# A change to a kernel

A Trainium2 kernel in raw Bass. Each change is traced through the code before it is run; then its result is given, and at the end why.

## The inputs

From the reference program:

~~~python
D_MODEL = 1024
BATCH = 1
SEQ = 256
DEPTH = 2
N_MIXERS = 2
DN_HEADS = 8
DN_HEAD_DIM = 128
DN_DIM = DN_HEADS * DN_HEAD_DIM
DN_CONV = 4
DN_CHUNK = 64
DN_IN = 4 * DN_DIM + 2 * DN_HEADS
MB_HEADS = 8
MB_HEAD_DIM = D_MODEL // MB_HEADS
MB_DIM = MB_HEADS * MB_HEAD_DIM
MB_BLOCK = 256
MB_TOPK = 3
MB_QCHUNK = 16
D_FF = 4 * D_MODEL
RMS_EPS = 1e-6
N_DN_LAYERS = (DEPTH + 1) // 2
N_MB_LAYERS = DEPTH // 2
DEPTH_2 = 1
CHUNK = 64
Q_BLOCK = 128
MEM_LEN = 256
HEAD_DIM = 64
BR_W = 512
N_BRANCH = 4
A_HEADS = BR_W // (2 * HEAD_DIM)
F_HEADS = BR_W // HEAD_DIM
CONV_W = BR_W
CONV_K = 31
SC_W = BR_W
SC_K = 3
IN_COLS = 3 * BR_W + (3 * BR_W + F_HEADS) + 2 * CONV_W + 3 * SC_W
X_HEADS = 4
X_HEAD_DIM = 128
X_W = X_HEADS * X_HEAD_DIM
D_FF_2 = 2816
FFN_K = 3
EPS = 1e-6
_drawn_inputs = setup_inputs
def setup_inputs(seed=0):
    out = dict(first_inputs(seed))
    for name, value in second_inputs(seed + 1).items():
        if name != "x":
            out[name + "_2"] = value
    return out
def setup_inputs(seed=0):
    import zlib
    import numpy as np
    out = dict(_drawn_inputs(seed))
    spreads = {}
    factors = {'dn_out_norm_g': 3.51,
     'b_fgt_2': 33.992,
     'lam_q1_2': 7.963,
     'lam_k1_2': 5.698,
     'lam_k2_2': 5.034,
     'diff_norm_2': 2.888,
     'b_glu_2': 8.0,
     'conv_dw_b_2': 4.078,
     'conv_ln_g_2': 2.929,
     'conv_ln_b_2': 8.0,
     'b_gate_2': 8.0,
     'ffn_dw_b_2': 3.634,
     'mlp_norm_g': 2.805}
    for name, (base, spread) in spreads.items():
        noise = np.random.default_rng([zlib.crc32(name.encode()), seed]).standard_normal(out[name].shape)
        drawn = base * np.exp(spread * noise) if base else spread * noise
        out[name] = __import__('jax').numpy.asarray(drawn.astype(out[name].dtype))
    for name, factor in factors.items():
        out[name] = (out[name] * factor).astype(out[name].dtype)
    return out
~~~

## The kernel

This version passes the check below. Parts that the changes do not touch are left out, as marked.

~~~python
from contextlib import ExitStack
import concourse.bass as bass
from concourse import mybir
F32 = mybir.dt.float32
F32R = mybir.dt.float32r
I32 = mybir.dt.int32
ALU = mybir.AluOpType
ACT = mybir.ActivationFunctionType
AX = mybir.AxisListType.X
P = 128
T = 256
NT = T // P
D = 1024
KT = D // P
# ... lines 15 to 19 left out
EPS = 1e-6
class Mark:
    def __init__(self, sem, value, step=0):
        self.sem, self.value, self.step = sem, value, step
# ... lines 24 to 28 left out
        self.sem, self.count = sem, 0
# ... lines 30 to 40 left out
        self.bank, self.n, self.step, self.ps = bank, n, step, bank.ps
        self.filled, self.freed = bank.filled, bank.freed
# ... lines 43 to 47 left out
        self.ps, self.filled, self.freed, self.count = ps, filled, freed, 0
    def use(self):
        self.count += 1
        return Use(self, self.count - 1)
# ... lines 52 to 57 left out
        self.sem, self.n = sem, 0
# ... lines 59 to 67 left out
        self.uba, self.uss, self.squares, self.on_d, self.y = uba, uss, squares, on_d, y
        self.pe_cum, self.dve_cum, self.uc, self.last = pe_cum, dve_cum, uc, last
        self.pe_turn, self.act_copy = pe_turn, act_copy
class Block:
    def __init__(self, U, use=None, dst=None, tokens=False, scale=1.0, uses=None):
        self.U, self.use, self.dst, self.tokens, self.scale, self.uses = U, use, dst, tokens, scale, uses
# ... lines 74 to 82 left out
class Attention:
    def __init__(self, e, scores, max, exp, normalise, turn, turned, values, y_hi, y_lo, diff, ready,
                 squares=None, root=None, scaled=None, turn_y=None):
        self.e, self.diff, self.ready = e, diff, ready
        self.scores, self.turn, self.values, self.turn_y = scores, turn, values, turn_y
        self.exp, self.turned, self.squares, self.y_hi = exp, turned, squares, y_hi
        self.max, self.normalise, self.scaled, self.y_lo = max, normalise, scaled, y_lo
        self.root = root
def build(nc, A, out):
    ctx = ExitStack()
    with ctx:
# ... lines 94 to 100 left out
        xhi = sb("xhi", [P, KT, T], F32R)
        xlo = sb("xlo", [P, KT, T], F32R)
# ... lines 103 to 108 left out
        ident = sb("ident", [P, P])
        ones = sb("ones", [P, P])
# ... lines 111 to 118 left out
        common = sb("common", [P, 9848])
# ... lines 120 to 130 left out
        G, O = banks[:4], banks[4:]
# ... lines 132 to 142 left out
        norm_kinds = [[Signal(sem(f"{kind}_{what}")) for what in ("sums", "means", "roots")]
                      for kind in ("turned", "product", "in_place")]
        xn_ready = Signal(sem("xn_ready"))
        x_hi = Signal(sem("x_hi"))
# ... lines 147 to 191 left out
        def split_hi(act, U, n=0, i=0):
# ... lines 193 to 200 left out
            nc.scalar.activation(whi[:, s, :], raw[:, r, :], ACT.Copy).then_inc(hi_ready, 1)
# ... lines 202 to 215 left out
        def first_split_hi(act, half):
            act.wait_ge(raw_in[0] if half else first_in, 16)
            nc.scalar.activation(whi[:, 0, FIRST[half]], raw[:, 0, FIRST[half]], ACT.Copy)\
# ... lines 219 to 226 left out
        def first_product(pe, use, norm):
            wh, wl = wview(whi, 0, KT), wview(wlo, 0, KT)
            pe.wait_ge(use.freed, use.n)
            for half in range(2):
                tiles = [(f, k) for f in range(2) for k in range(4 * half, 4 * half + 4)]
                for q in (half, 2 + half):
                    pe.wait_ge(norm.hi[q].sem, norm.hi[q].value)
                if half:
                    pe.wait_ge(hi_ready, 1)
                else:
                    pe.wait_ge(first_hi.sem, first_hi.value)
                for f, k in tiles:
                    fs = slice(f * P, (f + 1) * P)
                    ins = pe.matmul(use.ps[:, f * T:(f + 1) * T], wh[:, k, fs], xhi[:, k, :], start=(f == 0 and k == 0),
                                    stop=False, skip_group_check=True)
                    if f == 0 and k == 0:
                        ins.then_inc(unit_begun, 1)
                if half:
                    pe.wait_ge(lo_ready, 1)
                else:
                    pe.wait_ge(first_lo.sem, first_lo.value)
                for f, k in tiles:
                    fs = slice(f * P, (f + 1) * P)
                    pe.matmul(use.ps[:, f * T:(f + 1) * T], wl[:, k, fs], xhi[:, k, :], start=False, stop=False,
                              skip_group_check=True)
                for q in (half, 2 + half):
                    pe.wait_ge(norm.parts[q].freed, norm.parts[q].n + 1)
                for f, k in tiles:
                    fs = slice(f * P, (f + 1) * P)
                    ins = pe.matmul(use.ps[:, f * T:(f + 1) * T], wh[:, k, fs], xlo[:, k, :], start=False,
                                    stop=(f == 1 and k == KT - 1), skip_group_check=True)
            ins.then_inc(use.filled, 1)
        def mm3(pe, o, shi, slo, mhi, mlo, first, last, begins_unit=False):
            ins = pe.matmul(o, shi, mhi, start=first, stop=False, skip_group_check=True)
            if begins_unit:
                ins.then_inc(unit_begun, 1)
            pe.matmul(o, shi, mlo, start=False, stop=False, skip_group_check=True)
            return pe.matmul(o, slo, mhi, start=False, stop=last, skip_group_check=True)
# ... lines 265 to 267 left out
        def narrow_product(pe, use):
            for k in range(KT):
                ins = mm3(pe, use.ps[:, 0:T], smh[:, k, :], sml[:, k, :], xhi[:, k, :], xlo[:, k, :], k == 0,
                          k == KT - 1)
            ins.then_inc(use.filled, 1)
        def narrow_copy(act, use, n):
            act.wait_ge(use.filled, use.n + 1)
            nc.scalar.activation(head_rows[0:n, 0:T], use.ps[0:n, 0:T], ACT.Copy).then_inc(use.freed, 1)
        def narrow_turn(pe, use, turned, n):
            pe.wait_ge(use.freed, use.n + 1)
            if turned.n:
                pe.wait_ge(turned.freed, turned.n)
            for t in range(NT):
                ins = pe.transpose(turned.ps[:, n * t:n * t + n], head_rows[0:n, t * P:(t + 1) * P], ident[0:n, 0:n])
            ins.then_inc(turned.filled, 1)
        def wview(w, s, k):
            return w[:, s, :].rearrange("p (k n) -> p k n", k=k)
        def gemm_features(pe, U, use, ahi, alo, n=0, i=0, kts=KT, wk0=0, begins=True, norm=None):
            s = U % RING
            pe.wait_ge(lo_ready, at_unit(U + 1, n, i))
            if use.n:
                pe.wait_ge(use.freed, use.at(i))
            wh, wl = wview(whi, s, KT), wview(wlo, s, KT)
            order = [(f, k) for f in range(2) for k in range(kts)]
            if norm:
                order = [(f, k) for half in range(2) for f in range(2) for k in range(4 * half, 4 * half + 4)]
            for f, k in order:
                if norm and f == 0 and k % 4 == 0:
                    for use_ in (norm.parts[k // 4], norm.parts[2 + k // 4]):
                        pe.wait_ge(use_.freed, use_.n + 1)
                fs = slice(f * P, (f + 1) * P)
                ins = mm3(pe, use.ps[:, f * T:(f + 1) * T], wh[:, wk0 + k, fs], wl[:, wk0 + k, fs],
                          ahi[:, k, :], alo[:, k, :], f == 0 and k == 0,
                          f == 1 and k == kts - 1, begins and f == 0 and k == 0)
            ins.then_inc(use.filled, 1)
        def features_part(pe, U, use, ahi, alo, first, last):
            s = U % RING
            if first == 0:
                pe.wait_ge(lo_ready, U + 1)
                if use.n:
                    pe.wait_ge(use.freed, use.n)
            wh, wl = wview(whi, s, KT), wview(wlo, s, KT)
            for n in range(first, last):
                f, k = n // KT, n % KT
                fs = slice(f * P, (f + 1) * P)
                ins = mm3(pe, use.ps[:, f * T:(f + 1) * T], wh[:, k, fs], wl[:, k, fs], ahi[:, k, :], alo[:, k, :],
                          n == 0, n == 2 * KT - 1, n == 0)
            if last == 2 * KT:
                ins.then_inc(use.filled, 1)
# ... lines 317 to 329 left out
        def gemm_rows(pe, U, uses, ahi, alo, first=False, last=False, n=0, i=0):
# ... lines 331 to 347 left out
        def gemm_rows_by_tile(pe, Us, uses, operands, ready, first=False, between=None, late=None):
# ... lines 349 to 408 left out
        stage_rows = common[:, 6144:6656].rearrange("p (g n) -> p g n", g=4)
# ... lines 410 to 420 left out
        trio = [common[:, 1536 * p_:1536 * (p_ + 1)] for p_ in range(2)]
        lanes = [common[:, 3072 + 384 * x:3072 + 384 * (x + 1)] for x in range(4)]
        conv_u = common[:, 4608:4608 + 4 * 286].rearrange("p (f t) -> p f t", f=4)
        conv_y = common[:, 5752:5752 + 1024].rearrange("p (f t) -> p f t", f=4)
        diag_f = common[:, 6776:6776 + 1024].rearrange("p (b t) -> p b t", b=8)
        xk = common[:, 7800:7800 + 1024].rearrange("p (f t) -> p f t", f=4)
        xv = common[:, 8824:8824 + 1024].rearrange("p (t n) -> p t n", t=2)
        norm_x = common[:, 0:2048].rearrange("p (t n) -> p t n", t=2)
        hid_r = common[:, 2048:3072].rearrange("p (b n) -> p b n", b=2)
        hid_q = common[:, 3072:4096].rearrange("p (b n) -> p b n", b=2)
# ... lines 431 to 438 left out
        def load_gain(pool, g, units=0):
            if g < len(gains):
                if units:
                    pool.wait_ge(lo_ready, gain_units[g - 2] + units)
# ... lines 443 to 461 left out
        def dve_mean_square(dve, r, t):
            c = r.c + t
            dve.wait_ge(r.ss[2 * t + 1].sem, r.ss[2 * t + 1].value)
            nc.vector.tensor_scalar(nms[:, c:c + 1], nss[:, 2 * c:2 * c + 1], nss[:, 2 * c + 1:2 * c + 2], EPS,
# ... lines 466 to 472 left out
        def transposed_norm(src, g_ap, src_ready, dst_hi, dst_lo, spread=None):
# ... lines 474 to 496 left out
            def pe_tile(pe, t):
                for k in range(2):
# ... lines 499 to 502 left out
                    for j in range(4):
                        ins = pe.transpose(uses[q].ps[:, j * P:(j + 1) * P],
                                           norm_x[:, t, (4 * k + j) * P:(4 * k + j + 1) * P], ident[:, :])
# ... lines 506 to 514 left out
            def act_part(act, q):
                act.wait_ge(uses[q].filled, uses[q].n + 1)
                nc.scalar.activation(part(dst_hi, q), ps4(q), ACT.Copy).then_inc(hi[q].sem, 1)
# ... lines 518 to 541 left out
        def add_normed_rows(uses, g_ap):
# ... lines 543 to 546 left out
            def act_tile(act, t):
                for k in range(2):
                    use = uses[2 * t + k]
                    act.wait_ge(use.filled, use.n + 1)
                    act_squares(act, r, t, k, use.ps[:, :],
                                common[:, 2048 + 512 * (2 * t + k):2560 + 512 * (2 * t + k)])
# ... lines 553 to 603 left out
        def act_hand_over(act, norm, last, kv=None):
# ... lines 605 to 615 left out
        def dve_hand_over(dve, add, norm, last, kv=None):
# ... lines 617 to 625 left out
        def keep_clocked(pe, use, n):
            if use.n:
                pe.wait_ge(use.freed, use.n)
            for _ in range(n):
                pe.matmul(use.ps[:, 0:P], ident[:, :], ones[:, :], start=True, stop=True, skip_group_check=True)
        def pe_hand_over(pe, norm, kv=None, spare=0, ahead=0):
# ... lines 632 to 662 left out
        def pool_tiles(pool, *chain, units=6):
# ... lines 664 to 666 left out
            for n in chain:
                load_gain(pool, n.g + 2, units)
        def mlp(up, down, norm):
# ... lines 670 to 684 left out
            acc = [b.use() for b in O]
# ... lines 686 to 702 left out
            def pe_f(pe):
                gemm_features(pe, a0, ua[0], xhi, xlo, norm=norm)
                gemm_features(pe, a1, ua[1], xhi, xlo)
                pe.wait_ge(lo_s[0].sem, lo_s[0].value)
                gemm_rows(pe, d0, acc, hhi[:, 0], hlo[:, 0], first=True)
                with pe.Fori(0, loop) as i:
                    gemm_features(pe, L[0], ul[0], xhi, xlo, 4, i)
                    pe.wait_ge(hid_lo.sem, lo_s[1].value + 2 * i)
                    gemm_rows(pe, L[1], acc, hhi[:, 1], hlo[:, 1], n=4, i=i)
                    gemm_features(pe, L[2], ul[1], xhi, xlo, 4, i)
                    pe.wait_ge(lo_l[0].sem, lo_l[0].at(i))
                    gemm_rows(pe, L[3], acc, hhi[:, 0], hlo[:, 0], n=4, i=i)
                gemm_features(pe, ta, ut[0], xhi, xlo)
                pe.wait_ge(hid_lo.sem, lo_s[1].value + 2 * loop)
                gemm_rows(pe, td, acc, hhi[:, 1], hlo[:, 1])
                gemm_features(pe, tb, ut[1], xhi, xlo)
# ... lines 719 to 747 left out
        HN = 8
        qkv = extra[:, 96:96 + 6144].rearrange("p (f t) -> p f t", f=24)
        zt = common[:, 0:2048].rearrange("p (f t) -> p f t", f=8)
        sq = common[:, 2048:6144].rearrange("p (f t) -> p f t", f=16)
        def chains_of(flat_):
            return [flat_[:, 512 * c:512 * c + 512].rearrange("p (h n) -> p h n", h=4) for c in range(4)]
        yb = chains_of(common[:, 2048:4096])
        xi = chains_of(common[:, 4096:6144])
        bm = chains_of(common[:, 6144:8192])
        dk = [common[:, 8192 + 512 * p_:8704 + 512 * p_].rearrange("p (h n) -> p h n", h=4) for p_ in range(2)]
        xt = [v.rearrange("p (h n) -> p h n", h=4) for v in (common[:, 9216:9728], dn_x[:, :])] + dk
# ... lines 759 to 767 left out
        yt = [common[:, 6144 + 1024 * g:7168 + 1024 * g] for g in range(2)]
# ... lines 769 to 779 left out
        nbk, nbek, kdec = (sm[:, 208 + 16 * j:224 + 16 * j].rearrange("p (t n) -> p t n", t=2) for j in range(3))
        sso, fo = (smo[:, 16 * j:16 * j + 16].rearrange("p (t n) -> p t n", t=2) for j in range(2))
        msn = smo[:, 32:64]
        def deltanet_in(norm):
            W = A["dn_w_in"][0]
            units = [unit(features(W, 256 * u)) for u in range(12)]
# ... lines 786 to 814 stand in the diff
                    if u == 0:
                        constants.pe(pe)
                        pe.wait_ge(sm_lo.sem, sm_lo.value)
                        narrow_product(pe, una)
# ... lines 819 to 834 stand in the diff
                                                     ACT.Silu).then_inc(silus[u].sem, 1)
            def act_square(act, u):
                act.wait_ge(silus[u].sem, silus[u].value)
                s2 = slice(2 * u, 2 * u + 2)
                nc.scalar.activation(sq[:, s2, :], qkv[:, s2, :], ACT.Square).then_inc(squares[u].sem, 1)
# ... lines 840 to 845 stand in the diff
                        finish_unit(act, u - 1)
                    act.wait_ge(uses[u].filled, uses[u].n + 1)
                    for f in range(2):
                        ft = 2 * u + f
                        ins = nc.scalar.activation(qkv[:, ft, :], uses[u].ps[:, f * T:(f + 1) * T], ACT.Copy,
                                                   scale=convw[:, 3, ft:ft + 1])
# ... lines 852 to 861 left out
                    elif u == 6:
                        act.wait_ge(u_d.sem, u_d.value)
                        nc.scalar.activation(tmp[4], tmp[3], ACT.Ln).then_inc(l1.sem, 1)
                    if u >= 8:
# ... lines 866 to 868 left out
                        for hd in range(4):
                            n = 4 * (c // 2) + hd
                            ins = nc.scalar.activation(dgu[c][:, hd, :], upper[:, :], ACT.Copy,
# ... lines 872 to 876 left out
            def dve_scalars(dve, u):
# ... lines 878 to 885 left out
                elif u == 5:
# ... lines 887 to 895 left out
                elif u == 7:
                    dve.wait_ge(l1.sem, l1.value)
                    link(dve, nc.vector.tensor_tensor(tmp[1], tmp[1], tmp[4], ALU.add))
                    dve.wait_ge(al.sem, al.value)
                    link(dve, nc.vector.tensor_tensor(tmp[1], tmp[1], bc3(alog, 2), ALU.mult))
                    nc.vector.tensor_scalar(gg, tmp[1], -1.0, None, ALU.mult).then_inc(g_d.sem, 1)
                elif u == 9:
                    dve.wait_ge(ugc.filled, ugc.n + 1)
# ... lines 904 to 915 stand in the diff
                    dve.wait_ge(first_tap[u].sem, first_tap[u].value)
                    for j in (2, 1, 0):
                        for f in range(2):
                            ft = 2 * u + f
                            sh = 3 - j
                            if j < 2:
# ... lines 922 to 925 left out
                            if j == 0 and f == 1:
                                ins.then_inc(uses[u].freed, 1)
                            else:
                                ins.then_inc(dve_self.sem, dve_self.add(1))
                    dve_scalars(dve, u)
# ... lines 931 to 941 stand in the diff
            act.wait_ge(b.use.filled, b.use.n + 1)
            nc.scalar.activation(zt[:, 2 * j:2 * j + 2, :], two(b.use.ps[:, :]), func).then_inc(b.use.freed, 1)
        def deltanet_chains(proj):
            B = G + O
            una, ugc, roots, gates_spread = proj.uc
# ... lines 947 to 991 left out
            def four(pe, use, lhs, rhs):
                free(pe, use)
                for hd in range(4):
                    ins = pe.matmul(blk(use, hd), lhs(hd), rhs(hd), start=(hd == 0), stop=(hd == 3),
                                    skip_group_check=True)
                ins.then_inc(use.filled, 1)
            def turn_four(pe, use, src):
                free(pe, use)
                for hd in range(4):
                    ins = pe.transpose(blk(use, hd), src(hd), ident[:, :])
# ... lines 1002 to 1006 left out
            def four_blocks(pe, use, lhs, rhs):
                free(pe, use)
                for hd in range(4):
                    for b, rows in enumerate(HALF_ROWS):
                        ins = pe.matmul(sub(use, hd, rows), lhs(hd, b, rows), rhs(hd, b, rows), start=(hd == 0),
                                        stop=(hd == 3), skip_group_check=True)
                ins.then_inc(use.filled, 1)
            def turn_blocks(pe, use, src):
                free(pe, use)
                for hd in range(4):
                    for rows in HALF_ROWS:
                        ins = pe.matmul(sub(use, hd, rows), src(hd, rows), ident[rows, rows], start=(hd == 0),
                                        stop=(hd == 3), skip_group_check=True)
                ins.then_inc(use.filled, 1)
            def pe_z(pe, j, a, b):
                features_part(pe, z[j].U, z[j].use, xhi, xlo, a, b)
# ... lines 1023 to 1032 left out
            def pe_keys(pe, c):
                pe.wait_ge(keys_spread[c].sem, keys_spread[c].value)
                free(pe, uRB[c])
                pe.matmul(uRB[c].ps[:, :], ones[:, :], flat(dgb[c]), start=True, stop=True).then_inc(uRB[c].filled, 1)
            def pe_turn_first(pe, c):
                pe.wait_ge(b_done[c].sem, b_done[c].value)
                turn_blocks(pe, uT[c], lambda hd, rows: xt[c][rows, hd, 0:64])
            def pe_setup(pe):
                pe_decays(pe, 0)
                pe_decays(pe, 1)
# ... lines 1043 to 1049 stand in the diff
                pe_keys(pe, 0)
                pe_decays(pe, 3)
                pe_z(pe, 0, 4, 7)
                pe_keys(pe, 1)
                pe_gram(pe, 2)
# ... lines 1055 to 1069 left out
            def pe_levels(pe):
# ... lines 1071 to 1084 left out
                for c in range(4):
# ... lines 1086 to 1088 left out
                    for hd in range(4):
                        ins = pe.matmul(sub(use, hd, second), bm[c][first, hd, second], xi_[c][first, hd, :],
                                        start=(hd == 0), stop=(hd == 3), skip_group_check=True)
                    ins.then_inc(use.filled, 1)
                for c in range(4):
# ... lines 1094 to 1097 left out
                    for hd in range(4):
                        ins = pe.matmul(sub(use, hd, first), yb_[c][second, hd, :], xt[c][second, hd, second],
                                        start=(hd == 0), stop=(hd == 3), skip_group_check=True)
                    ins.then_inc(use.filled, 1)
            def pe_output(pe):
# ... lines 1103 to 1133 left out
                for g in range(2):
                    pe_z(pe, 3, 10 * g, 10 + 6 * g)
                    for pr in range(2):
                        pe.wait_ge(on_d[g][pr].sem, on_d[g][pr].value)
                        free(pe, uY[g][pr])
                        for e in range(2):
                            for t in range(NT):
                                ins = pe.transpose(uY[g][pr].ps[:, e * T + t * P:e * T + (t + 1) * P],
                                                   on[g][t][:, 2 * pr + e, :], ident[:, :])
# ... lines 1143 to 1152 left out
            def act_keys(act, c):
                g, t = CH[c]
                act.wait_ge(nbk_d.sem, nbk_d.value)
                for hd in range(4):
                    n = 4 * g + hd
                    ins = nc.scalar.activation(dgb[c][:, hd, :], ident[:, :], ACT.Copy, scale=nbk[:, t, n:n + 1])
                ins.then_inc(keys_spread[c].sem, 1)
            def act_ident(act, c):
                act.wait_ge(uG[c].freed, uG[c].n + 1)
                nc.scalar.activation(xt[c][:, :, 0:64], bc3(block_ident, 4), ACT.Copy).then_inc(ident_in[c].sem, 1)
            def act_turned(act, c, use):
                act.wait_ge(use.filled, use.n + 1)
                nc.scalar.activation(flat(xi_[c]), use.ps[:, 0:256], ACT.Copy).then_inc(use.freed, 1)
            def act_move_block(act, c):
                rows = HALF_ROWS[1]
                nc.scalar.activation(xt[c][rows, :, rows], xt[c][rows, :, 0:64], ACT.Copy).then_inc(moved[c].sem, 1)
            def act_clear_block(act, c):
                rows = HALF_ROWS[1]
                act.wait_ge(moved[c].sem, moved[c].value)
                nc.scalar.activation(xt[c][rows, :, 0:64], bc3(ident[rows, 0:64], 4), ACT.Copy)\
                    .then_inc(cleared[c].sem, 1)
            def act_setup(act):
# ... lines 1175 to 1187 left out
                act_z(act, z[0], 0, ACT.Copy)
# ... lines 1189 to 1191 left out
                act_z(act, z[1], 1, ACT.Copy)
                act_turned(act, 3, uT[3])
            def act_levels(act):
                for s in range(6):
                    for c in range(4):
# ... lines 1197 to 1199 left out
                        nc.scalar.activation(flat(yb_[c])[rows], use.ps[rows, 0:256], ACT.Copy).then_inc(use.freed, 1)
                    if s < 2:
                        split_hi(act, z[s].U)
                    elif s == 2:
# ... lines 1204 to 1206 left out
                        proj.act_copy(act)
# ... lines 1208 to 1214 left out
            def act_copy(act, dst, use):
                act.wait_ge(use.filled, use.n + 1)
                nc.scalar.activation(flat(dst), use.ps[:, :], ACT.Copy).then_inc(use.freed, 1)
# ... lines 1218 to 1223 left out
            def act_output(act):
                act.wait_ge(kdec_d.sem, kdec_d.value)
                act.wait_ge(rq_d.sem, rq_d.value)
                for g in range(2):
                    act.wait_ge(uK[g].filled, uK[g].n + 1)
                    for hd in range(4):
                        n = 4 * g + hd
                        ins = nc.scalar.activation(kd[g][:, hd, :], blk(uK[g], hd), ACT.Copy,
                                                   scale=kdec[:, 0, n:n + 1])
                    ins.then_inc(uK[g].freed, 1)
                for g in range(2):
                    act_copy(act, uu[g][0], uU0[g])
                for g in range(2):
                    act_copy(act, st[g], uS[g])
                    act_copy(act, on[g][0], uO0[g])
                act.wait_ge(uO0[0].freed, uO0[0].n + 1)
                act_output_squares(act, 0, 0)
                for g in range(2):
                    act_copy(act, uu[g][1], uU1[g])
# ... lines 1243 to 1249 left out
                for g in range(2):
                    for pr in range(2):
                        act.wait_ge(uY[g][pr].freed, uY[g][pr].n + 1)
                        nc.scalar.activation(parts[g][pr][0], ytmp(g, pr), ACT.Copy).then_inc(y_hi[g][pr].sem, 1)
# ... lines 1254 to 1260 left out
            parts = [[(hhi[:, pr], hlo[:, pr]) for pr in range(2)],
                     [(xhi[:, 2 * pr:2 * pr + 2, :], xlo[:, 2 * pr:2 * pr + 2, :]) for pr in range(2)]]
# ... lines 1263 to 1295 left out
                for rows in HALF_ROWS:
                    ins = nc.vector.copy_predicated(xt[c][rows, :, 0:64], bc3(levels[rows, 0, :].bitcast(I32), 4),
                                                    bm[c][rows, :, rows])
                ins.then_inc(b_done[c].sem, 1)
            def dve_setup(dve):
                dve_scales(dve)
# ... lines 1302 to 1308 stand in the diff
                dve_first(dve, 2)
                dve_first(dve, 3)
                dve_decays(dve)
                dve.wait_ge(kl_a.sem, kl_a.value)
                nc.vector.tensor_tensor(kdec[:, 0, :], kdec[:, 0, :], rk[:, 0, :], ALU.mult).then_inc(kdec_d.sem, 1)
# ... lines 1314 to 1335 left out
            def dve_output(dve):
# ... lines 1337 to 1357 left out
                for g in range(2):
                    hs = slice(4 * g, 4 * g + 4)
                    dve.wait_ge(o_ss[g].sem, o_ss[g].value)
                    nc.vector.tensor_scalar(fo[:, :, hs], sso[:, :, hs], 1.0 / 128, EPS, ALU.mult, ALU.add)\
# ... lines 1362 to 1375 left out
                for n in range(5):
                    if n < 4:
# ... lines 1378 to 1380 left out
                        elif n == 2:
# ... lines 1382 to 1407 left out
            return Part(pe=pe_f, act=act_f, dve=dve_f, pool=pool_f, on_d=on_d[0], y=y_lo, parts=parts[0] + parts[1],
                        pe_turn=pool_first)
        def rows_gemm(W, operands, ready, inner=None):
            n_units = len(operands)
            us = [unit(rows(W, 256 * k)) for k in range(n_units)]
            acc = [b.use() for b in O]
# ... lines 1414 to 1422 left out
            def act_f(act):
                for k, u in enumerate(us[:-1]):
# ... lines 1425 to 1427 left out
                    elif inner and k == 1:
                        inner.act_parts(act)
            def dve_f(dve):
                for k, u in enumerate(us[:-1]):
# ... lines 1432 to 1434 left out
                    elif inner and k == 1:
# ... lines 1436 to 1441 left out
        def block_product(pe, b, ahi=xhi, alo=xlo, norm=None):
            if b.tokens:
                gemm_tokens(pe, b.U, b.use, ahi, alo)
            else:
                gemm_features(pe, b.U, b.use, ahi, alo, norm=norm)
        def block_copy(act, b):
            act.wait_ge(b.use.filled, b.use.n + 1)
            nc.scalar.activation(b.dst, b.use.ps[:, :], ACT.Copy, scale=b.scale).then_inc(b.use.freed, 1)
# ... lines 1450 to 1458 left out
        def attend(e, q_use, k_use, v_use, q, k, v, n_lane, kind, slopes=None, ydst=None,
                   extra_scores=None, full=False, vbanks=None, lbuf=None, scale=1.0, banks=O):
# ... lines 1461 to 1475 left out
            def pe_scores(pe):
                pe.wait_ge(q_use.freed, q_use.n + 1)
                pe.wait_ge(k_use.freed, k_use.n + 1)
                for x in range(n_lane):
                    if us[x].n:
                        pe.wait_ge(us[x].freed, us[x].n)
                    for t, (a_, b_) in enumerate(segs):
                        last = extra_scores is None
                        ins = pe.matmul(us[x].ps[:, a_:b_], q(x, t), k(x, 256 if full or t else 128),
                                        start=last or t == 0, stop=last, skip_group_check=True)
# ... lines 1486 to 1558 left out
            def pe_turn(pe):
                for x in t_lanes:
                    pe.wait_ge(p_done[x // per].sem, p_done[x // per].value)
                    if ut[x].n:
                        pe.wait_ge(ut[x].freed, ut[x].n)
                    for _, _, a_, b_ in blocks:
                        ins = pe.transpose(ut[x].ps[:, b_:b_ + P], buf[x][:, a_:a_ + P], ident[:, :])
                    ins.then_inc(ut[x].filled, 1)
            def act_turn(act):
                for x in t_lanes:
                    act.wait_ge(ut[x].filled, ut[x].n + 1)
                    nc.scalar.activation(buf[x], ut[x].ps[:, 0:W_], ACT.Copy).then_inc(ut[x].freed, 1)
            def pe_values(pe):
                if v_use:
                    pe.wait_ge(v_use.freed, v_use.n + 1)
                for n, x in enumerate(t_lanes):
                    pe.wait_ge(ut[x].freed, ut[x].n + 1)
                    if kind == "diff":
# ... lines 1577 to 1579 left out
                        pe.matmul(u.ps[:, 0:P], buf[x][:, 0:P], v(n, 0), start=True, stop=True,
                                  skip_group_check=True)
                        pe.matmul(u.ps[:, P:2 * P], buf[x][:, P:2 * P], v(n, 0), start=True, stop=False,
                                  skip_group_check=True)
                        pe.matmul(u.ps[:, P:2 * P], buf[x][:, 2 * P:3 * P], v(n, 1), start=False,
                                         stop=True, skip_group_check=True).then_inc(u.filled, 1)
# ... lines 1586 to 1592 left out
                    elif full:
# ... lines 1594 to 1603 left out
                    pe.matmul(o[:, 0:256], v(x, 0), buf[x][:, 0:256], start=True, stop=False,
                              skip_group_check=True)
                    if full:
                        ins = pe.matmul(o[:, 0:256], v(x, 1), buf[x][:, 256:512], start=False, stop=True,
                                        skip_group_check=True)
                    else:
                        ins = pe.matmul(o[:, P:2 * P], v(x, 1), buf[x][:, 256:384], start=False, stop=True,
                                        skip_group_check=True)
# ... lines 1612 to 1614 left out
            if kind != "diff":
                def act_y(act):
                    for n, u in enumerate(uv):
                        act.wait_ge(u.filled, u.n + 1)
                        nc.scalar.activation(ydst(0, n), u.ps[:, 0:w], ACT.Copy).then_inc(y_hi[n].sem, 1)
# ... lines 1620 to 1624 left out
                return Attention(e=e, scores=pe_scores, max=dve_max, exp=act_exp, normalise=dve_scale, turn=pe_turn,
                            turned=act_turn, values=pe_values, y_hi=act_y, y_lo=dve_y,
# ... lines 1627 to 1639 left out
            def pool_rt(pool):
                pool.wait_ge(o_ss.sem, o_ss.value)
                nc.gpsimd.tensor_scalar(msa, msa, 1.0 / P, EPS, ALU.mult, ALU.add)\
# ... lines 1643 to 1653 left out
            def pe_on(pe):
# ... lines 1655 to 1657 left out
                for n in range(2):
                    for t in range(NT):
                        ins = pe.transpose(uy.ps[:, n * T + t * P:n * T + (t + 1) * P],
                                           head_rows[:, n * T + t * P:n * T + (t + 1) * P],
                                               ident[:, :])
                ins.then_inc(uy.filled, 1)
            def act_y2(act):
                act.wait_ge(uy.filled, uy.n + 1)
                nc.scalar.activation(ydst(0, 0), uy.ps[:, :], ACT.Copy, scale=diff_g8).then_inc(y_hi[0].sem, 1)
                nc.scalar.activation(mx[:, 44:45], ra[:, 0:1], ACT.Copy).then_inc(y_hi[1].sem, 1)
# ... lines 1668 to 1671 left out
            return Attention(e=e, scores=pe_scores, max=dve_max, exp=act_exp, normalise=dve_scale, turn=pe_turn,
                        turned=act_turn, values=pe_values, squares=act_ss, root=pool_rt, scaled=dve_on,
                        turn_y=pe_on, y_hi=act_y2, y_lo=dve_y2, diff=True, ready=[uy.done])
        def attention_pe(pe, a, e):
            if e == a.e:
                a.scores(pe)
            elif e == a.e + 2:
                a.turn(pe)
            elif e == a.e + 3:
                a.values(pe)
            elif e == a.e + 4 and a.diff:
                a.turn_y(pe)
        def attention_act_early(act, a, e):
            if e == a.e + 3:
                a.turned(act)
            elif e == a.e + 4:
                (a.squares if a.diff else a.y_hi)(act)
            elif e == a.e + 5 and a.diff:
# ... lines 1690 to 1693 left out
        def attention_dve(dve, a, e):
            if e == a.e + 1:
                a.max(dve)
            elif e == a.e + 2:
                a.normalise(dve)
            elif e == a.e + 4:
                (a.scaled if a.diff else a.y_lo)(dve)
            elif e == a.e + 5 and a.diff:
# ... lines 1702 to 1710 left out
        def moba(norm, WO):
            W = A["mb_w_in"][0]
# ... lines 1713 to 1719 left out
            heads = []
            for n in range(4):
                qu, ku, vu = (b.use for b in blocks[3 * n:3 * n + 3])
                heads.append(attend(
# ... lines 1724 to 1729 left out
                    lbuf=lanes, banks=G if n == 3 else O))
            acc = [b.use() for b in O]
            ready = [a.ready for a in heads]
            last = heads[3]
            def pe_f(pe):
                for e in range(12):
                    block_product(pe, blocks[e], norm=None if e else norm)
                    for a in heads:
# ... lines 1738 to 1744 left out
            def act_f(act):
                for e in range(12):
                    for a in heads:
                        attention_act_early(act, a, e)
                    split_hi(act, blocks[e].U)
                    for a in heads:
                        attention_act_late(act, a, e)
                    block_copy(act, blocks[e])
                heads[2].y_hi(act)
                split_hi(act, us[0])
                last.exp(act)
                last.turned(act)
# ... lines 1757 to 1759 left out
            def dve_f(dve):
                for e in range(12):
                    for a in heads:
                        attention_dve(dve, a, e)
                    split_lo(dve, blocks[e].U)
                heads[2].y_lo(dve)
# ... lines 1766 to 1775 left out
        def forget_gates(norm):
            un, ug, uc = O[0].use(), O[0].use(), O[1].use()
# ... lines 1778 to 1786 left out
            def pe_turn(pe):
                narrow_turn(pe, un, ug, 8)
            def act_copy(act):
                narrow_copy(act, un, 8)
            def pe_cum(pe):
# ... lines 1792 to 1794 left out
                pe.matmul(uc.ps[:, 0:8], upper[:, :], lf[:, 0:8], start=True, stop=True, skip_group_check=True)
                pe.matmul(uc.ps[:, 8:16], ones[:, :], lf[:, 0:8], start=True, stop=False, skip_group_check=True)
                pe.matmul(uc.ps[:, 8:16], upper[:, :], lf[:, 8:16], start=False, stop=True,
                                  skip_group_check=True).then_inc(uc.filled, 1)
# ... lines 1799 to 1833 left out
            def dve_cum(dve):
                dve.wait_ge(uc.filled, uc.n + 1)
                nc.vector.tensor_copy(c_col, uc.ps[:, 0:16]).then_inc(uc.freed, 1)
            return Part(pe=pe_f, act=act_f, dve=dve_f, pe_cum=pe_cum, dve_cum=dve_cum, uc=uc, pe_turn=pe_turn,
                        act_copy=act_copy)
        def block2(norm, gates0):
            W = A["w_in_2"][0]
# ... lines 1841 to 1851 left out
            sgc = common[:, 0:1024]
            for j in range(4):
                S.append(block_of(W, C0 + 256 * j, bank()))
            sx, sbb = common[:, 1536:2560], common[:, 6776:7800]
            su = common[:, 2560:2560 + 4 * 258].rearrange("p (f t) -> p f t", f=4)
# ... lines 1857 to 1890 left out
            def act_short_hi(act):
                act.wait_ge(ys_d.sem, ys_d.value)
                nc.scalar.activation(bhi[:, 12:16, :].rearrange("p f t -> p (f t)"), sbb, ACT.Copy)\
# ... lines 1894 to 1963 left out
            heads, acc, gate_uses, ln = [], [], {}, []
# ... lines 1965 to 2037 left out
            def pe_var(pe):
# ... lines 2039 to 2041 left out
                for t in range(NT):
                    for f in range(4):
                        ins = pe.matmul(uvv.ps[:, t:t + 1], sqv[:, f, t * P:(t + 1) * P], ones[:, 0:1],
                                        start=(t == 0 and f == 0), stop=(t == 1 and f == 3),
                                        skip_group_check=True)
# ... lines 2047 to 2060 left out
            def pe_spread(pe):
# ... lines 2062 to 2064 left out
                pe.matmul(ur.ps[:, 0:T], ones[:, :], roots, start=True, stop=True).then_inc(ur.filled, 1)
# ... lines 2066 to 2070 left out
            def act_silu(act):
# ... lines 2072 to 2077 left out
                nc.scalar.activation(bhi[:, 8:12, :], conv_y, ACT.Copy).then_inc(s_a.sem, 1)
# ... lines 2079 to 2235 left out
        def memory_block(j, norm):
# ... lines 2237 to 2241 left out
            def act_f(act):
                act.wait_ge(b.use.filled, b.use.n + 1)
                dst = xk[:, 2 * j:2 * j + 2, :] if j < 2 else xv[:, :, 256 * (j - 2):256 * (j - 1)]
                nc.scalar.activation(dst, two(b.use.ps[:, :]), ACT.Copy).then_inc(b.use.freed, 1)
            return Part(pe=pe_f, act=act_f, last=b.use, y=b.U)
        def cross_attention(norm, kv):
            W = A["w_xq_2"][0]
# ... lines 2249 to 2277 left out
        def conv_mlp(norm):
            W, WD = A["w_up_2"][0], A["w_down_2"][0]
# ... lines 2280 to 2392 left out
            def act_last(act):
# ... lines 2394 to 2399 left out
                for f in range(2):
                    act.wait_ge(z_pr[f].sem, z_pr[f].value)
                    nc.scalar.activation(hhi[:, z.p, f, :], z_part(prod[z.p], f), ACT.Copy).then_inc(z_hi[f].sem, 1)
# ... lines 2403 to 2485 left out
        def narrow(n, loaded, hi_m, lo_m):
            def act_f(act):
                act.wait_ge(loaded, 16)
                act.wait_ge(narrow_padded, 1)
                nc.scalar.activation(smh[:, :, 0:n], smr[:, :, 0:n], ACT.Copy).then_inc(hi_m.sem, 1)
# ... lines 2491 to 2495 left out
        def turned_constants():
# ... lines 2497 to 2504 left out
            def act_f(act):
# ... lines 2506 to 2508 left out
                nc.scalar.activation(fc[:, 3 * P:3 * P + g_rows[3]], use.ps[:, 3 * P:3 * P + g_rows[3]],
                                     ACT.Copy).then_inc(use.freed, 1)
# ... lines 2511 to 2827 left out
~~~

## The check

Each version is built for the chip and then run in the instruction-level simulator with its race detector on. The run must end, and the outputs must be finite and agree with the reference within bounds. A version can fail by a data race, a semaphore race, a deadlock, NaN or inf, wrong values, a read of memory that it has not written, or a refusal by the build. The simulator fills memory that was never written with NaN and refuses most reads of bytes that still belong to an earlier tile.

## Change 1, to the kernel above

~~~diff
--- before.py
+++ after.py
@@ -786,29 +786,39 @@
             uses = [G[u % 4].use() for u in range(12)]
             una, uba = O[0].use(), O[0].use()
             ugc = O[2].use()
-            uss = {x: O[3].use() for x in (1, 0)}
+            uss = {1: O[3].use(), 0: O[1].use()}
+            ust = {1: O[3].use(), 0: O[1].use()}
+            sum_rows = [common[:, 512 * x:512 * x + 512] for x in range(2)]
             first_tap, silus = a2d.many(12), Signal(sem("dn_silu")).many(12)
             squares = Signal(sem("dn_square")).many(8)
             al, e1, e2, l1 = Signal(sem("dn_scalar_act")).many(4)
             z_d, u_d, g_d = Signal(sem("dn_scalar_dve")).many(3)
             roots = dict(zip((1, 0), Signal(sem("dn_root")).many(2)))
             gates_spread = Signal(sem("dn_gates_spread")).many(4)
-            def pe_square_sum(pe, x, n):
-                if n == 0 and uss[x].n:
-                    pe.wait_ge(uss[x].freed, uss[x].n)
-                t, hd = n // HN, n % HN
-                return pe.matmul(uss[x].ps[:, n:n + 1], sq[:, 8 * x + hd, t * P:(t + 1) * P], ones[:, 0:1],
-                                 start=(n == 0), stop=(n == 15), skip_group_check=True)
+            def pe_square_sums(pe, x):
+                use = uss[x]
+                if use.n:
+                    pe.wait_ge(use.freed, use.n)
+                pe.wait_ge(squares[4 * x + 3].sem, squares[4 * x + 3].value)
+                for j in range(2):
+                    for c in range(4):
+                        ins = pe.matmul(use.ps[32 * c:32 * c + 32, T * j:T * j + T], ones[:, 0:32],
+                                        sq[:, 8 * x + 2 * c + j, :], start=(j == 0), stop=(j == 1),
+                                        skip_group_check=True)
+                ins.then_inc(use.filled, 1)
+            def act_square_sums(act, x):
+                act.wait_ge(uss[x].filled, uss[x].n + 1)
+                nc.scalar.activation(sum_rows[x], uss[x].ps[:, :], ACT.Copy).then_inc(uss[x].freed, 1)
+            def pe_turn_sums(pe, x):
+                pe.wait_ge(uss[x].freed, uss[x].n + 1)
+                if ust[x].n:
+                    pe.wait_ge(ust[x].freed, ust[x].n)
+                for n in range(4):
+                    ins = pe.transpose(ust[x].ps[:, n * P:n * P + P], sum_rows[x][:, n * P:n * P + P], ident[:, :])
+                ins.then_inc(ust[x].filled, 1)
             def pe_in(pe):
                 for u in range(12):
-                    if u == 10:
-                        for n in range(16):
-                            features_part(pe, units[u], uses[u], xhi, xlo, n, n + 1)
-                            if n == 0:
-                                pe.wait_ge(squares[7].sem, squares[7].value)
-                            ins = pe_square_sum(pe, 1, n)
-                        ins.then_inc(uss[1].filled, 1)
-                    elif u == 0:
+                    if u == 0:
                         first_product(pe, uses[0], norm)
                     else:
                         gemm_features(pe, units[u], uses[u], xhi, xlo)
@@ -819,16 +829,18 @@
                     elif u == 2:
                         narrow_turn(pe, una, uba, 16)
                     elif u == 9:
+                        pe_square_sums(pe, 1)
                         pe.wait_ge(tables_built, 1)
                         pe.wait_ge(g_d.sem, g_d.value)
                         pe.matmul(ugc.ps[:, 0:16], upper[:, :], sm[:, 48:64], start=True, stop=True,
                                   skip_group_check=True)
                         pe.matmul(ugc.ps[:, 16:24], ones[:, :], sm[:, 48:56], start=False, stop=True,
                                   skip_group_check=True).then_inc(ugc.filled, 1)
-            def pe_query_sums(pe):
-                for n in range(16):
-                    ins = pe_square_sum(pe, 0, n)
-                ins.then_inc(uss[0].filled, 1)
+                    elif u == 10:
+                        pe_turn_sums(pe, 1)
+                        pe_square_sums(pe, 0)
+                    elif u == 11:
+                        pe_turn_sums(pe, 0)
             def finish_unit(act, u):
                 act.wait_ge(uses[u].freed, uses[u].n + 1)
                 nc.scalar.activation(qkv[:, 2 * u:2 * u + 2, :], qkv[:, 2 * u:2 * u + 2, :],
@@ -840,6 +852,8 @@
             def act_in(act):
                 for u in range(12):
                     split_hi(act, units[u])
+                    if u >= 10:
+                        act_square_sums(act, 11 - u)
                     if u == 1:
                         narrow_copy(act, una, 16)
                     if u:
@@ -904,12 +918,15 @@
                     link(dve, nc.vector.tensor_copy(gcum, ugc.ps[:, 0:16].rearrange("p (t n) -> p t n", t=2)))
                     nc.vector.tensor_tensor(kdec[:, 0, :], ugc.ps[:, 16:24], gcum[:, 0, :], ALU.subtract)\
                         .then_inc(ugc.freed, 1)
-                elif u == 10:
-                    dve_square_means(dve, 1)
+                elif u >= 10:
+                    dve_square_means(dve, 11 - u)
             def dve_square_means(dve, x):
-                dve.wait_ge(uss[x].filled, uss[x].n + 1)
-                nc.vector.tensor_scalar(msn[:, 16 * x:16 * x + 16], uss[x].ps[:, 0:16], EPS, None, ALU.add)\
-                    .then_inc(uss[x].freed, 1)
+                dve.wait_ge(ust[x].filled, ust[x].n + 1)
+                turned = ust[x].ps[:, :].rearrange("p (j t c r) -> p j t c r", j=2, t=NT, c=4)
+                heads = msn[:, 16 * x:16 * x + 16].rearrange("p (t c j) -> p j t c", t=NT, c=4)
+                for j in range(2):
+                    ins = nc.vector.tensor_scalar(heads[:, j], turned[:, j, :, :, 0], EPS, None, ALU.add)
+                ins.then_inc(ust[x].freed, 1)
             def dve_in(dve):
                 for u in range(12):
                     split_lo(dve, units[u])
@@ -931,11 +948,10 @@
             def pool_in(pool):
                 for x in (1, 0):
                     cs = slice(16 * x, 16 * x + 16)
-                    pool.wait_ge(uss[x].freed, uss[x].n + 1)
+                    pool.wait_ge(ust[x].freed, ust[x].n + 1)
                     nc.gpsimd.tensor_tensor(rsq[:, cs], msn[:, cs], mhalf[:, 0:16], ALU.pow).then_inc(roots[x].sem, 1)
             return Part(pe=pe_in, act=act_in, dve=dve_in, pool=pool_in, uc=(una, ugc, roots, gates_spread),
-                        pe_turn=pe_query_sums, act_copy=lambda act: finish_unit(act, 11),
-                        dve_cum=lambda dve: dve_square_means(dve, 0))
+                        act_copy=lambda act: finish_unit(act, 11))
         def z_block(j, bank):
             return block_of(A["dn_w_in"][0], 3 * D + 256 * j, bank)
         def act_z(act, b, j, func):
@@ -1043,7 +1059,6 @@
                 pe_gram(pe, 0)
                 pe_cross(pe, 0)
                 pe_gram(pe, 1)
-                proj.pe_turn(pe)
                 pe_cross(pe, 1)
                 pe_decays(pe, 2)
                 pe_z(pe, 0, 0, 4)
@@ -1302,7 +1317,6 @@
                 dve_matrices(dve, 0)
                 dve_matrices(dve, 1)
                 dve_first(dve, 0)
-                proj.dve_cum(dve)
                 dve_first(dve, 1)
                 dve_matrices(dve, 2)
                 dve_matrices(dve, 3)
~~~

### Trace

1. Hunks in order.
- Uses: `uss[0]` moves from `O[3]` to `O[1]`. New `ust` takes one use each of `O[3]` and `O[1]`. New `sum_rows` is `common[:, 0:512]` for x=0 and `common[:, 512:1024]` for x=1.
- `pe_square_sum` becomes `pe_square_sums` (ones stationary, M=32, N=256), `act_square_sums` (PSUM to `sum_rows`) and `pe_turn_sums` (four transposes).
- `pe_in`: unit 10 loses its interleaving; sums(1) at 9, turn(1) and sums(0) at 10, turn(0) at 11. `pe_query_sums` goes.
- `act_in`: `act_square_sums(act, 11 - u)` after `split_hi` for u=10, 11.
- `dve_scalars`: `u >= 10`; `dve_square_means` reads the turned layout with two instructions.
- `pool_in` waits on `ust[x].freed`. The Part loses `pe_turn` and `dve_cum`.
- `pe_setup` and `dve_setup` drop their calls.

2. Matmul shapes. Output `use.ps[32 * c:32 * c + 32, T * j:T * j + T]` is 32 partitions by 256 columns. Stationary `ones[:, 0:32]` is K=128, M=32; moving `sq[:, 8 * x + 2 * c + j, :]` is 128 by 256. The output starts at 0, 32, 64 or 96, which the Trainium skill's TensorE page gives as the legal column positions. All operands start at SBUF partition 0, so there is one row tile, and different column tiles may share a bank.

3. Do the start flags destroy sums? The order is j=0 with c=0..3, all `start=True`, then j=1 with c=0..3, `start=False`. The skill's PSUM page says a first matmul clears written bits over the bank in the quadrants it writes. For c=2, j=0, quadrant 2 is cleared and columns 0:256 are written. Its j=1 matmul meets clear bits in columns 256:512 and overwrites. Even a wider clear would do no harm, because nothing accumulates onto an earlier result. All 128 by 512 words are written before `act_square_sums` reads `uss[x].ps[:, :]`.

4. Index mapping. Row 32c+r, column 256j+128t+token holds the sum for head 2c+j. Transpose n reads columns 128n..128n+127, so n=2j+t, and writes column 128n+32c+r on partition token. The rearrangement `(j t c r)` with sizes 2, 2, 4, 32 covers 512 and matches. The destination `(t c j)` has index 8t+2c+j, that is 8t+hd, the old `n = t*8 + hd`. Sample: x=1, t=1, head 5 means c=2, j=1; the source column is 256+128+64=448, the destination 16+8+5=29. The old code put n=13 at 16+13=29. The values agree. Both sides of each DVE instruction are [128, 2, 4], with one PSUM input and fp32 output to SBUF, which is legal.

5. Bank counting on `O[3]`: let `uss[1].n` = a, so `ust[1].n` = a+1. PE fills a, ACT waits filled >= a+1 and frees; PE waits freed >= a+1, transposes and fills a+2; DVE waits filled >= a+2 and frees a+2; Pool waits freed >= a+2. On `O[1]` with b the chain is identical. ACT and DVE both increment `freed`, but the DVE increment follows PE's wait on ACT's, so the order is fixed. The constants' bank and the creation point of its use are left out; whether it shares `O[1]` in another order cannot be read.

6. Deadlock at u=9? PE finishes `gemm_features` of unit 9, then waits on `squares[7]`. That needs `silus[7]`, from `finish_unit(7)` in ACT iteration 8, which needs `uses[7].freed` from DVE iteration 7. None needs `ugc`. The exact line calling `act_square` is left out. If it stands in iteration 8 or 9, ACT can reach it, since units 8 and 9 are already filled. PE then waits for `g_d` (DVE u=7) and fills `ugc` for DVE u=9.

7. u=10: ACT runs `split_hi(10)`, then waits `uss[1].filled`, issued at PE's u=9. DVE finishes u=9 and runs `split_lo(10)`; PE's gemm 10 gets its `lo_ready` from an earlier `split_lo`. PE then waits `uss[1].freed`, already coming from ACT, turns, and does sums(0) after `squares[3]`. DVE's u=10 taps wait for `first_tap[10]`, which needs only gemm 10, then for `ust[1].filled`. No wait points back.

8. u=11: ACT runs `split_hi(11)`, then waits `uss[0].filled`, issued at the end of PE's u=10, which needs neither ACT 11 nor DVE 11. PE gemm 11 gets its `lo_ready` from an earlier `split_lo`, and DVE 10's last wait is met by turn(1). Then turn(0) follows and DVE 11 gets its sums. `uses[10].freed` is given before `dve_scalars(10)`, so `finish_unit(10)` is free too. The whole chain advances.

9. Does `sum_rows` collide inside `common`? `norm_x` is `common[:, 0:2048]`, read by PE transposes before unit 0. ACT writes `sum_rows[1]` after `uss[1].filled`, which a later PE matmul raises, and matmuls complete in program order. `sq` starts at 2048. `zt` covers 0:2048, and `act_z(act, z[0], 0, ...)` writes 0:512 only after `b.use.filled` of z[0], a PE matmul later than turn(0). z[1] covers 512:1024 in the same way. `dgu`, written by ACT from u=8, has its address among left-out lines; a placement in 0:1024 would be clobbered, but no printed line puts it there.

10. Is `ones` ready? Previously the first sums came at u=10, behind `pe.wait_ge(tables_built, 1)` at u=9. Now `pe_square_sums(pe, 1)` stands in front of that wait and reads `ones[:, 0:32]`. Should `ones` be written by the instructions behind `tables_built`, this read would be unordered unless `squares[7]` carries the order. The builder lines are left out. The same wait must also cover `upper`, so its presence does not show that `ones` is late. `ident`, declared beside `ones`, is read from the norm's transposes onward. This stays open, with no printed line making it a fault.

11. Removed pieces. `proj.pe_turn(pe)` and `proj.dve_cum(dve)` both go together with their Part fields, and no unpaired wait on `uss[0]` remains in print. `roots[0]` is now raised earlier, by Pool, after the DVE frees `ust[0]`. The chains' next use of `O[1]` waits for that free, which DVE 11 gives. `unit_begun` for unit 10 still rises once, through `begins` in `gemm_features`, where `n == 0` did it before.

12. Two DVE writes to `msn` with the increment on the second: the DVE queue is strict FIFO and the two write disjoint columns. Pool waits on the second's completion, and the first precedes it in the same pipeline. The PSUM reads of both are likewise finished before the bank is reused.

13. Weighing: layout, written bits, counts and the wait graph all close. The riskiest new access is the early read of `ones` ahead of `tables_built`, closed only by unseen set-up; a data race there would be the first alternative. The riskiest printed access is `sum_rows` under `zt`, closed by `act.wait_ge(b.use.filled, b.use.n + 1)`. The forecast is a pass.

Verdict before the run: it passes the check (chance of passing: 73 in 100).

### Result

The version passed the check.

## Why change 1 passed

A near version failed with a data race:

~~~text
RaceCondition: Single-core race (core 0)
READ(xhi) without proper synchronization with prior op WRITE(xhi) which is Activation instruction #12, but this READ is only synchronized with Activation instructions through #11.
Prior Instruction I-548 : ACT Activation wait:S[filled3]>=1 out=[dt.float32r@xhi_set+1152:[[2048, 128], [256, 4], [1, 128]]] in=[dt.float32@bank3_set:[[512, 128], [1, 512]], 0, 1, 0] func=ActivationFunctionType.Copy  update:S[x_hi]++1
[cut]
~~~

From that version to this one:

~~~diff
--- before.py
+++ after.py
@@ -819,5 +819,8 @@
             def pe_in(pe):
                 for u in range(12):
-                    gemm_features(pe, units[u], uses[u], xhi, xlo)
+                    if u == 0:
+                        first_product(pe, uses[0], norm)
+                    else:
+                        gemm_features(pe, units[u], uses[u], xhi, xlo)
                     if u == 0:
                         constants.pe(pe)
~~~

The place is the `u == 0` dispatch in `pe_in`. This change turns `elif u == 0:` into `if u == 0:` when it removes the interleaved unit 10. Here `first_product(pe, uses[0], norm)` stays behind that test.

Inside it, `pe.wait_ge(norm.hi[q].sem, norm.hi[q].value)` covers parts 0 and 2 before `k` 0 to 3, and parts 1 and 3 before `k` 4 to 7. `pe.wait_ge(norm.parts[q].freed, norm.parts[q].n + 1)` stands before the `xlo` matmuls.

The near version sent unit 0 through `gemm_features(pe, units[u], uses[u], xhi, xlo)`. There `norm` is `None`, so neither kind of norm wait is issued. Its message names I-548, an ACT copy into `xhi` that raises `x_hi`. Its offset 1152 is 4·256 + 128, so it writes `k` 4 to 7 of the second token tile, part 3. The read is ordered only through Activation #11, and this write is #12. The cut message does not name the reader; it is likely the unit-0 matmul on `xhi[:, 4, :]`.

The rule that a read needs synchronization covering the write comes from the message. The missing wait is in the code.

The new sums hold because `filled` and `freed` alternate over PE, ACT, PE, DVE and Pool, and because the `(j t c r)` view matches the layout that the transposes write.

On a chip. No chip run of this version is shown, and a pass in the simulator leaves that open.

The trace in hindsight. The forecast was right. Steps 4 to 8 carry it: layout, counts and the wait graph of the sums.

The trace never tested the rewritten `u == 0` branch, where the near version broke.

Step 7 is false in "`first_tap[10]`, which needs only gemm 10". The ACT queue must first pass `act_square_sums(act, 1)`, which waits for `uss[1].filled`. PE raises that at its u=9, so there is still no cycle.

Step 6 rested on the unprinted call of `act_square`, steps 9 and 10 on the unprinted place of `dgu` and the set-up of `ones`, and step 5 on the constants' bank. The pass settles these doubts for the simulator only.

To carry over. When a change rewrites the branches of a loop that picks a special first unit, check that the first trip still reaches the routine that waits for each freshly written operand part. Do this as well as tracing the new work.
